# A change to a kernel

A Trainium2 kernel in raw Bass. Each change is traced through the code before it is run; then its result is given, and at the end why.

## The inputs

From the reference program:

~~~python
D_MODEL = 1024
BATCH = 1
SEQ = 256
DEPTH = 1
CHUNK = 64
LEFT_CHUNKS = 8
BAND = LEFT_CHUNKS + 1
ATTN_HEADS = 8
HEAD_DIM = 64
ATTN_WIDTH = ATTN_HEADS * HEAD_DIM
REL_MAX = 256
REL_SIZE = (CHUNK - 1) + REL_MAX + 1
SSM_WIDTH = D_MODEL // 2
SSM_GROUP = 16
SSM_GROUPS = SSM_WIDTH // SSM_GROUP
SSM_STATE = 64
DT_MIN = 0.001
DT_MAX = 0.1
N_BRANCHES = 2
IN_WIDTH = 3 * ATTN_WIDTH + SSM_WIDTH + N_BRANCHES * D_MODEL
N_EXPERTS = 32
TOP_K = 4
D_EXPERT = D_MODEL
SWIGLU_LIMIT = 7.0
SWIGLU_ALPHA = 1.702
EXPERT_BLOCK = 256
LN_EPS = 1e-5
DEEPNORM_ALPHA = (2 * DEPTH) ** 0.25
DEEPNORM_BETA = (8 * DEPTH) ** -0.25
NEG_INF = -1e30
kernel_name = "streaming_hybrid_relattn_s5_moe"
~~~

The reference program's inputs, by name, type and shape:

~~~text
x: float32 [1, 256, 1024]
ln_in_g: float32 [1024]
ln_in_b: float32 [1024]
w_in: float32 [1, 1024, 4096]
b_gate: float32 [1, 2048]
rel_bias: float32 [1, 8, 320]
lam_re: float32 [1, 32, 64]
lam_im: float32 [1, 32, 64]
log_dt: float32 [1, 32]
ssm_b_re: float32 [1, 32, 64, 16]
ssm_b_im: float32 [1, 32, 64, 16]
ssm_c_re: float32 [1, 32, 16, 64]
ssm_c_im: float32 [1, 32, 16, 64]
ssm_d: float32 [1, 512]
w_glu: float32 [1, 512, 1024]
w_up_attn: float32 [1, 512, 1024]
w_up_ssm: float32 [1, 512, 1024]
w_o: float32 [1, 1024, 1024]
ln1_g: float32 [1, 1024]
ln1_b: float32 [1, 1024]
router_w: float32 [1, 1024, 32]
router_b: float32 [1, 32]
w_gate_up: float32 [1, 32, 1024, 2048]
b_gate_up: float32 [1, 32, 2048]
w_down: float32 [1, 32, 1024, 1024]
b_down: float32 [1, 32, 1024]
ln2_g: float32 [1, 1024]
ln2_b: float32 [1, 1024]
~~~

## The kernel

This version passes the check below. Parts that the changes do not touch are left out, as marked.

~~~python
from contextlib import ExitStack
import numpy as np
import concourse.bass as bass
from concourse import mybir
F32 = mybir.dt.float32
I32 = mybir.dt.int32
U32 = mybir.dt.uint32
ALU = mybir.AluOpType
ACT = mybir.ActivationFunctionType
AX_X = mybir.AxisListType.X
P = 128
T = 256
TT = T // P
D = 1024
KD = D // P
AW = 512
KA = AW // P
HEADS, HD = 8, 64
CHUNK = 64
REL = 320
GS = 16
NST = 64
ST = 16
E = 32
# ... lines 25 to 27 left out
PAIRS = E // 2
# ... lines 29 to 33 left out
TWO_PI = 6.2831845
INV_2PI = float(1.0 / (2.0 * np.pi))
GELU_A, GELU_C = 0.044715, 0.7978845608028654
FAR = 1000.0
# ... lines 38 to 44 stand in the diff
        def sb(name, shape, dt=F32):
            return ctx.enter_context(nc.sbuf_tensor(name, shape, dt))
        def sem(name):
            return ctx.enter_context(nc.semaphore(name))
        gu_ring = sb("gu_ring", [P, 2, KD, 2 * D])
        dn_ring = sb("dn_ring", [P, KD, D])
        stream = [gu_ring[:, 0, 2 * s:2 * s + 2, :].rearrange("p a n -> p (a n)") for s in range(4)]
# ... lines 52 to 58 stand in the diff
        ct_raw = bc_raw[:, 512:1024].rearrange("p (r i c) -> p r i c", r=2, i=ST)
# ... lines 60 to 66 stand in the diff
        V = dn[:, 3072:4096].rearrange("p (a n) -> p a n", a=TT)
        relb = dn[:, 4096:6144].rearrange("p (h j) -> p h j", h=HEADS)
        CT = dn[:, 6144:7168].rearrange("p (r i c) -> p r i c", r=2, i=ST)
        uT = dn[:, 7168:8192].rearrange("p (b t) -> p b t", b=4)
# ... lines 71 to 75 left out
        wide = sb("wide", [P, 2048])
        s_re = wide[:, 0:1024].rearrange("p (i t) -> p i t", i=4)
# ... lines 78 to 84 stand in the diff
        sel4 = [wide[:, 1536:1792].rearrange("p (q c) -> p q c", q=4), wide[:, 1792:2048].rearrange("p (q c) -> p q c", q=4)]
# ... lines 86 to 92 stand in the diff
        actT = mid[:, 0:512].rearrange("p (k c) -> p k c", k=4)
        ysb = mid[:, 512:1024]
# ... lines 95 to 97 left out
        bdn = mid[:, 2048:3072]
        ln2_rows = [hT_mem[:, 1024:2048], mid[:, 2048:3072]]
        attnT_m = sb("attnT", [P, 1024])
        attnT = attnT_m[:, :].rearrange("p (j t) -> p j t", j=KA)
        GTz = attnT_m[:, :].rearrange("p (a f t) -> p a f t", a=2, f=2)
        consts = sb("consts", [P, O_END])
        ident = consts[:, O_ID:O_ID + 128]
# ... lines 105 to 111 stand in the diff
        gx = sb("gx", [P, TT, ROUNDS * E])
        decay = sb("decay", [P, ST])
        turn = sb("turn", [P, ST])
# ... lines 115 to 119 left out
        psums = sb("psums", [P, 2, HEADS])
# ... lines 121 to 124 left out
        ex = sb("ex", [P, TT, 8])
        mask = sb("mask", [P, TT, E])
# ... lines 127 to 133 stand in the diff
        ones = sb("ones", [P, P])
        ps = [ctx.enter_context(nc.psum_tensor(f"ps{i}", [P, 512], F32)) for i in range(8)]
        psA, psB, psY, psM = ps[4], ps[5], ps[6], ps[7]
        x_in = [sem(f"x_in{i}") for i in range(TT)]
        const_in, cols_in, bc_in, relb_in, rb_in = (sem(n) for n in ("const_in", "cols_in", "bc_in", "relb_in", "rb_in"))
        rw_in, lnin_in, ln1_in, bgu_in, bdn_in, ln2_in = (sem(n) for n in ("rw_in", "lnin_in", "ln1_in", "bgu_in", "bdn_in", "ln2_in"))
        w_loaded = [sem(f"w_loaded{s}") for s in range(4)]
        gu_loaded = [[sem(f"gu_loaded{a}_{k}") for k in range(KD)] for a in range(2)]
        dn_loaded = [sem(f"dn_loaded{j}") for j in range(4)]
        vec_chain, act_chain, pool_chain = sem("vec_chain"), sem("act_chain"), sem("pool_chain")
        xhat_ready, hT_psum, hT_act, hT_vec = sem("xhat_ready"), sem("hT_psum"), sem("hT_act"), sem("hT_vec")
# ... lines 145 to 153 stand in the diff
        mix_ready, wo_done, h1_ready, h1T_psum, h1T_act, h1T_vec = (sem(n) for n in ("mix_ready", "wo_done", "h1_ready", "h1T_psum", "h1T_act", "h1T_vec"))
        ln1_done = sem("ln1_done")
        logit_psum, top_ready, topexp, mask_ready, pos_psum, gd_ready, gdT_psum, gdT_ready = (
            sem(n) for n in ("logit_psum", "top_ready", "topexp", "mask_ready", "pos_psum", "gd_ready", "gdT_psum", "gdT_ready"))
        gd_zero, bdn_zero = sem("gd_zero"), sem("bdn_zero")
        gdT_used, var_ready, rstd_ready = sem("gdT_used"), sem("var_ready"), sem("rstd_ready")
        slots_ready, count_ready, pad_ready = sem("slots_ready"), sem("count_ready"), sem("pad_ready")
        gtz_zero = sem("gtz_zero")
        p_ready, gather_psum, xt_ready = sem("p_ready"), sem("gather_psum"), sem("xt_ready")
        sel_ready, gu_done, gu_used, dn_used = sem("sel_ready"), sem("gu_done"), sem("gu_used"), sem("dn_used")
        pg_ready, gt_psum, gt_ready = sem("pg_ready"), sem("gt_psum"), sem("gt_ready")
# ... lines 165 to 173 stand in the diff
        blocks += [w.rearrange("(k p) n -> p k n", p=P) for w in (w_glu, w_us, w_ua)]
        blocks += [w_o[:, c:c + 512].rearrange("(k p) n -> p k n", p=P) for c in (0, 512)]
# ... lines 176 to 182 stand in the diff
        def gu_src(e, k):
            return w_gu[e, k * P:(k + 1) * P, :]
        def dn_src(e, j):
            return w_dn[e, 2 * j * P:2 * (j + 1) * P, :].rearrange("(k p) n -> p k n", p=P)
        block = ctx.enter_context(nc.Block())
        @block.sync
# ... lines 189 to 195 stand in the diff
                for a in range(2):
                    ks = slice(a * nk // 2, (a + 1) * nk // 2)
                    sp.dma_start(dst[:, ks, :], src[:, ks, :]).then_inc(w_loaded[i % 4], 16)
            for tt in range(TT):
                sp.dma_start(h[:, tt, :], x[tt * P:(tt + 1) * P, :]).then_inc(x_in[tt], 16)
            load_block(0)
            sp.dma_start(bc_raw, bc_d).then_inc(bc_in, 16)
            for i in range(1, 4):
                load_block(i)
            for a in range(2):
                sp.dma_start(relb[CHUNK * a:CHUNK * a + CHUNK, :, :],
                             bass.AP(tensor=rel_bias.tensor, offset=0, ap=[[1, CHUNK], [REL, HEADS], [1, 256]])).then_inc(relb_in, 16)
            for i in range(4, len(blocks)):
                load_block(i)
            def load_gu(e, a, k):
                sp.dma_start(gu_ring[:, a, k, :], gu_src(e, k)).then_inc(gu_loaded[a][k], 16)
# ... lines 212 to 222 stand in the diff
            sp.wait_ge(proj_done, G_END)
            load_gu(0, 0, 4)
            load_gu(0, 0, 5)
            sp.wait_ge(mix_ready, KD)
            load_gu(1, 1, 6)
            load_gu(1, 1, 7)
            sp.wait_ge(wo_done, 3)
            load_gu(0, 0, 6)
            load_gu(0, 0, 7)
            sp.wait_ge(wo_done, 4)
# ... lines 233 to 272 left out
            for tt in range(TT):
                sp.wait_ge(out_ready, tt + 1)
                sp.dma_start(out[tt * P:(tt + 1) * P, :], h[:, tt, :]).then_inc(out_done, 16)
            sp.wait_ge(out_done, 16 * TT)
        @block.scalar
        def _(act):
            chain = [0]
            def link(ins):
                chain[0] += 1
                ins.then_inc(act_chain, 1)
                act.wait_ge(act_chain, chain[0])
# ... lines 284 to 296 stand in the diff
                link(act.activation(sinT[:, b], sinT[:, b], ACT.Sin, scale=TWO_PI))
                link(act.activation(cosT[:, b], cosT[:, b], ACT.Square))
                act.activation(cosT[:, b], cosT[:, b], ACT.Copy, scale=-2.0, bias=1.0).then_inc(table_ready, 1)
            for k in (0, 1, 4, 5):
# ... lines 301 to 306 stand in the diff
                src = bank_of(g)
# ... lines 308 to 318 stand in the diff
                    a, c = divmod(g - G_V, 2)
                    ins = act.activation(V[:, a, c * 256:(c + 1) * 256], src, ACT.Copy)
                else:
                    n = g - G_GATE
                    if n == 0:
                        act.wait_ge(ct_ready, 1)
                        act.wait_ge(bt_ready, 2)
                    ins = act.activation(gatesT[:, n, :], src, ACT.Sigmoid, bias=cols[:, C_GATE + n:C_GATE + n + 1])
                ins.then_inc(proj_act, 1)
# ... lines 328 to 336 left out
            for g in range(G_GATE + 4, G_GATE + 12):
# ... lines 338 to 344 stand in the diff
                a, Sx = ((0, S0), (1, S1))[i // 2]
# ... lines 346 to 354 stand in the diff
                act.activation(dst.rearrange("p h t -> p (h t)"), ps[2 + i][:, :], ACT.Copy).then_inc(pt_act, 1)
            for tt in range(TT):
                act.wait_ge(h1T_psum, 2 * tt + 2)
                act.activation(h1T[:, 4:8, tt * P:(tt + 1) * P], ps[2 * tt + 1][:, :].rearrange("p (k t) -> p k t", k=4), ACT.Copy).then_inc(h1T_act, 1)
# ... lines 359 to 365 stand in the diff
                act.activation(XT[:, 4 * i:4 * i + 4, :].rearrange("p k c -> p (k c)"), bank[:, :], ACT.Copy).then_inc(xt_ready, 1)
            def pair_work(it):
                for a in range(2):
                    n = it * 2 + a
                    act.wait_ge(xg_ready, n + 1)
                    act.activation(sig, xg, ACT.Sigmoid, scale=SWALPHA).then_inc(sig_ready, 1)
                    if a == 1:
                        act.wait_ge(gather_psum, it * 2 + 3)
                        act.activation(XT[:, 0:4, :].rearrange("p k c -> p (k c)"), psM[:, :], ACT.Copy).then_inc(xt_ready, 1)
                    act.wait_ge(gt_psum, n + 2)
                    act.activation(GTz[0:64, a, 0, :], psY[0:64, 0:256], ACT.Copy).then_inc(gt_ready, 1)
                    act.activation(GTz[64:128, a, 1, :], psY[64:128, 0:256], ACT.Copy).then_inc(gt_ready, 1)
                    act.wait_ge(at_psum, n + 1)
                    act.activation(actT[:, :, :].rearrange("p k c -> p (k c)"), psY[:, :], ACT.Copy).then_inc(at_ready, 1)
                    if a == 1:
                        act.wait_ge(gather_psum, it * 2 + 4)
                        act.activation(XT[:, 4:8, :].rearrange("p k c -> p (k c)"), psA[:, :], ACT.Copy).then_inc(xt_ready, 1)
# ... lines 383 to 393 left out
        def _(pool):
            chain = [0]
            def link(ins):
                chain[0] += 1
                ins.then_inc(pool_chain, 1)
                pool.wait_ge(pool_chain, chain[0])
            norms = [0]
            def inverse_deviation(tt):
# ... lines 402 to 408 stand in the diff
            for tt in range(TT):
                inverse_deviation(tt)
            pool.wait_ge(const_in, 16)
# ... lines 412 to 419 stand in the diff
            ci = lamw[:, 13, :].unsqueeze(2).to_broadcast([P, ST, GS])
# ... lines 421 to 430 left out
            ins.then_inc(ct_ready, 1)
            pool.wait_ge(pt_psum, 6)
            for r in range(2):
                pool.dma_start(rows[:, r, :], lnrows_d[r:r + 1, :].to_broadcast([P, D])).then_inc(lnin_in, 16)
            pool.memset(bdn[E:2 * E, :], 0.0).then_inc(bdn_zero, 1)
            pool.memset(bdn[2 * E:P, :], 0.0).then_inc(bdn_zero, 1)
            pool.dma_start(bdn[0:E, :], bdn_d).then_inc(bdn_in, 16)
            pool.wait_ge(bdn_zero, 2)
# ... lines 439 to 466 stand in the diff
            with pool.If(fullest > CAP):
                with pool.Fori(1, ROUNDS) as rnd:
# ... lines 469 to 475 left out
        def _(dve):
            chain = [0]
            def link(ins):
                chain[0] += 1
                ins.then_inc(vec_chain, 1)
                dve.wait_ge(vec_chain, chain[0])
# ... lines 482 to 554 left out
            def ssm_block(b):
                dve.wait_ge(table_ready, b + 1)
# ... lines 557 to 575 stand in the diff
                        dve.tensor_tensor_scan(zz[:, i], decay[:, n:n + 1].to_broadcast([P, T]), zz[:, i], 0.0,
                                               ALU.mult, ALU.add).then_inc(vec_chain, 1)
                        chain[0] += 1
                dve.wait_ge(vec_chain, chain[0])
# ... lines 580 to 582 left out
                dve.tensor_tensor(s_re, z_re, cs, ALU.mult).then_inc(vec_chain, 1)
                dve.tensor_tensor(tmp, z_im, sn, ALU.mult).then_inc(vec_chain, 1)
# ... lines 585 to 609 left out
            dve.tensor_tensor(gel, gel, uT, ALU.mult).then_inc(gelu_arg, 1)
# ... lines 611 to 613 left out
            for a, Sx in ((1, S1), (0, S0)):
                for c in range(2):
                    nk = CHUNK * (2 * a + c + 1)
# ... lines 617 to 625 stand in the diff
            dve.wait_ge(score_used, 12)
            for a, Sx in ((0, S0), (1, S1)):
                link(dve.tensor_reduce(negmax[:, a, :], Sx, AX_X, ALU.max))
# ... lines 629 to 644 stand in the diff
            for n in range(4):
                gated_ssm(n)
            for i in (0, 2, 4):
                dve.wait_ge(pt_psum, i + 1)
                dst = (PT0[:, 2 * i:2 * i + 2, :] if i < 4 else PT1[:, 4 * (i - 4):4 * (i - 4) + 4, :])
                dve.tensor_copy(dst.rearrange("p h t -> p (h t)"), ps[2 + i][:, :]).then_inc(pt_vec, 1)
            gated_ssm(4)
            gated_ssm(5)
            for i in range(2):
                dve.wait_ge(pv_psum, i + 1)
                dve.tensor_copy(attnT[:, 2 * i:2 * i + 2, :].rearrange("p j t -> p (j t)"), ps[2 + i][:, :]).then_inc(attn_ready, 1)
            gated_ssm(6)
            gated_ssm(7)
            for n in range(8):
                dve.wait_ge(proj_done, G_UA + n + 1)
# ... lines 660 to 666 stand in the diff
            def new_h(tt):
                norm_rows(tt, ln1_done, rows[:, 0, :], rows[:, 1, :])
                dve.wait_ge(ln1_done, tt + 1)
                dve.wait_ge(h1T_psum, 2 * tt + 1)
                dve.tensor_copy(h1T[:, 0:4, tt * P:(tt + 1) * P], ps[2 * tt][:, :].rearrange("p (k t) -> p k t", k=4)).then_inc(h1T_vec, 1)
# ... lines 672 to 725 left out
            def pair_work(it):
                for a in range(2):
                    n = it * 2 + a
                    dve.wait_ge(gt_psum, n + 1)
                    for tt in range(TT):
                        dve.tensor_scalar(PG[:, tt, :], slots, posx[:, tt, bass.ds(n, 1)], gx[:, tt, bass.ds(n, 1)],
                                          ALU.is_equal, ALU.mult).then_inc(pg_ready, 1)
                    if a == 0:
                        dve.wait_ge(gather_psum, it * 2 + 2)
                        next_rows(it + 1)
                    dve.wait_ge(gu_done, n + 3)
                    dve.tensor_scalar(xg, psA[:, :], LIMIT, None, ALU.min).then_inc(xg_ready, 1)
                    dve.tensor_scalar(xl, psB[:, :], LIMIT, -LIMIT, ALU.min, ALU.max).then_inc(ab_free, 1)
                    dve.wait_ge(xg_ready, n + 1)
                    dve.wait_ge(ab_free, n + 2)
                    dve.scalar_tensor_tensor(out=xl, in0=xl, scalar=1.0, in1=xg, op0=ALU.add, op1=ALU.mult).then_inc(lin_ready, 1)
                    dve.wait_ge(lin_ready, n + 1)
                    dve.wait_ge(sig_ready, n + 1)
                    dve.tensor_tensor(xl, xl, sig, ALU.mult).then_inc(act_ready, 1)
                    dve.wait_ge(dn_used, n * 4 + 4)
                    dve.tensor_copy(ysb, psY[:, :]).then_inc(y_ready, 1)
# ... lines 747 to 757 left out
            for tt in range(TT):
                dve.wait_ge(combined, 2 * E - 1 + tt)
                norm_rows(tt, out_ready, ln2_rows[0], ln2_rows[1], [ps[2 * tt + i][:, :] for i in range(2)])
        @block.tensor
        def _(pe):
            pe.wait_ge(const_in, 16)
            for tt in range(TT):
                pe.wait_ge(xhat_ready, tt + 1)
                for k in range(KD):
                    c = (k % 2) * 256 + tt * P
# ... lines 768 to 781 stand in the diff
                wv = stream[blk % 4].rearrange("p (k n) -> p k n", k=KD)
# ... lines 783 to 788 left out
            def inputs_of_states(b):
                if b == 0:
# ... lines 791 to 801 stand in the diff
                if b % 2:
                    pe.wait_ge(y_used, b)
                if b == 0:
                    pe.wait_ge(ct_ready, 1)
# ... lines 806 to 821 left out
            from_h(G_GATE + 4, 5)
# ... lines 823 to 848 stand in the diff
            for i in range(4):
                for hd in (2 * i, 2 * i + 1):
# ... lines 851 to 869 left out
                    ins.then_inc(pv_psum, 1)
# ... lines 871 to 879 stand in the diff
                wo = stream[blk % 4].rearrange("p (k n) -> p k n", k=KD)
# ... lines 881 to 890 left out
            def route(tt):
                pe.wait_ge(h1T_act, tt + 1)
                pe.wait_ge(h1T_vec, tt + 1)
# ... lines 894 to 899 stand in the diff
            out_projection(1, 0)
            transpose_h1(0)
            out_projection(1, 1, range(4))
# ... lines 903 to 913 stand in the diff
            pe.matmul(ps[6][:, E:2 * E], ones[:, :], mask[:, 0, :], start=True, stop=False)
            pe.matmul(ps[6][:, E:2 * E], upper, mask[:, 1, :], start=False, stop=True)
            pe.matmul(ps[6][:, 2 * E:3 * E], ones[:, :], mask[:, 0, :], start=True, stop=False)
            pe.matmul(ps[6][:, 2 * E:3 * E], ones[:, :], mask[:, 1, :], start=False, stop=True).then_inc(pos_psum, 1)
# ... lines 918 to 924 left out
            for tt in range(TT):
                pe.transpose(psB[:, 256 + tt * P:256 + (tt + 1) * P], Gd[:, tt, :], ident).then_inc(gdT_psum, 1)
# ... lines 927 to 943 stand in the diff
                for tt in range(TT):
# ... lines 945 to 951 stand in the diff
                        pe.wait_ge(xt_ready, it * 2 + 2)
                    pe.wait_ge(ab_free, n + 1)
                    for i, k in enumerate(K_ORDER):
                        pe.wait_ge(gu_loaded[a][k], it * 16 + 16)
                        for q in range(4):
                            bank, hf = (psA, psB)[q // 2], q % 2
                            ins = pe.matmul(bank[64 * hf:64 * hf + 64, :], XT[:, k, CAP * a:CAP * a + CAP], gu_ring[:, a, k, q * 512:(q + 1) * 512],
                                            start=(i == 0), stop=False, skip_group_check=True)
                        ins.then_inc(gu_used, 1)
                    pe.wait_ge(sel_ready, n + 1)
                    for q in range(4):
# ... lines 963 to 969 stand in the diff
                        ins = pe.transpose(psY[:, tt * P:(tt + 1) * P], PG[:, tt, :], ident)
                    ins.then_inc(gt_psum, 1)
                    if a == 0:
                        pe.wait_ge(p_ready, it * 4 + 8)
                        pe.wait_ge(xt_ready, it * 2 + 2)
                        gather(0, psM)
                    pe.wait_ge(act_ready, n + 1)
                    pe.wait_ge(gt_ready, n * 2 + 2)
                    for j in range(4):
                        ins = pe.transpose(psY[:, j * P:(j + 1) * P], xl[:, j * P:(j + 1) * P], ident)
                    ins.then_inc(at_psum, 1)
                    if a == 1:
                        gather(1, psA)
                    pe.wait_ge(at_ready, n + 1)
                    for i, j in enumerate(J_ORDER):
                        pe.wait_ge(dn_loaded[j], n * 16 + 16)
                        for k in (2 * j, 2 * j + 1):
                            for hf in range(2):
                                ins = pe.matmul(psY[64 * hf:64 * hf + 64, :], actT[:, k % 4, CAP * (k // 4):CAP * (k // 4) + CAP],
                                                dn_ring[:, k, hf * 512:(hf + 1) * 512], start=(i == 0 and k % 2 == 0), stop=(i == 3 and k % 2 == 1), skip_group_check=True)
# ... lines 990 to 996 stand in the diff
                with pe.Fori(1, ROUNDS) as rnd:
                    with pe.Fori(0, PAIRS) as pair:
# ... lines 999 to 1001 left out
def _consts():
    c = np.zeros((P, O_END), np.float32)
    c[:, O_ID:O_ID + 128] = np.eye(P)
    c[:, O_ALPHA:O_ALPHA + 128] = np.eye(P) * ALPHA
# ... lines 1006 to 1012 stand in the diff
    from concourse.bass_utils import run_bass_kernel_spmd
    a = {k: np.asarray(v) for k, v in inputs.items()}
# ... lines 1015 to 1032 left out
    ins, aps = {}, []
# ... lines 1034 to 1041 left out
~~~

## The check

Each version is built for the chip and then run in the instruction-level simulator with its race detector on. The run must end, and the outputs must be finite and agree with the reference within bounds. A version can fail by a data race, a semaphore race, a deadlock, NaN or inf, wrong values, a read of memory that it has not written, or a refusal by the build. The simulator fills memory that was never written with NaN and refuses most reads of bytes that still belong to an earlier tile. The race detector takes semaphore waits and drains, with what follows from them, as order. Queue order serves between TensorE's matmuls and transposes, except in the row-tile case below; on another engine it does not order a compute instruction's write after an earlier compute instruction's read, whatever the distance. It also counts as data races, when nothing orders them, two engines on one PSUM bank and 32-partition quadrant, reads included; two matmuls from different row tiles of one tiling mode into one bank and quadrant; and two Pool instructions in which different Q7 cores both read or both write the same 16 partitions, the cores being counted from each operand's start partition. A wait on an engine's compute instruction covers its earlier compute instructions. Most reads of SBUF or PSUM bytes last written under another tensor's name are refused, padding included.

## Change 1, to the kernel above

~~~diff
--- before.py
+++ after.py
@@ -38,7 +38,7 @@
 K_ORDER = [2, 3, 4, 5, 6, 7, 1, 0]
 J_ORDER = [1, 0, 2, 3]
 C_G, C_B, C_GATE, C_D, C_RE, C_IM, C_DT, C_END = 0, 8, 16, 32, 36, 52, 68, 84
-O_ID, O_UP, O_SLOT, O_TIME, O_MASK, O_ALPHA, O_END = 0, 128, 256, 384, 640, 648, 776
+O_ID, O_UP, O_SLOT, O_TIME, O_MASK, O_ALPHA, O_END = 0, 128, 256, 384, 640, 642, 770
 def trunk_and_moe(nc, x, w_in, w_glu, w_ua, w_us, w_o, w_gu, w_dn, rel_bias, router_w, router_b,
                   cols_d, bc_d, consts_d, lnrows_d, bgu_d, bdn_d, out):
     with ExitStack() as ctx:
@@ -52,7 +52,7 @@
         g1 = gu_ring[:, 1, :, :].rearrange("p k n -> p (k n)")
         cosT = g1[:, 0:4096].rearrange("p (b i t) -> p b i t", b=4, i=4)
         sinT = g1[:, 4096:8192].rearrange("p (b i t) -> p b i t", b=4, i=4)
-        BT = g1[:, 8192:12288].rearrange("p (r b m s) -> p r b m s", r=2, b=4, m=8)
+        BT = g1[:, 8192:9216].rearrange("p (r b m s) -> p r b m s", r=2, b=4, m=2)
         gatesT = g1[:, 12288:16384].rearrange("p (n t) -> p n t", n=16)
         bc_raw = g1[:, 12288:13312]
         bt_raw = bc_raw[:, 0:512].rearrange("p (r b s) -> p r b s", r=2, b=4)
@@ -60,7 +60,7 @@
         lamw = g1[:, 13312:13312 + 24 * ST].rearrange("p (n i) -> p n i", i=ST)
         ctw = g1[:, 14336:14336 + 1024].rearrange("p (r i c) -> p r i c", r=4, i=ST)
         dn = dn_ring[:, :, :].rearrange("p k n -> p (k n)")
-        QZ = dn[:, 0:2048].rearrange("p (h t) -> p h t", h=HEADS)
+        QT = dn[:, 0:1024].rearrange("p (j t) -> p j t", j=KA)
         KT = dn[:, 2048:3072].rearrange("p (j t) -> p j t", j=KA)
         PT0 = dn[:, 0:2048].rearrange("p (h t) -> p h t", h=HEADS)
         PT1 = dn[:, 2048:3072].rearrange("p (h t) -> p h t", h=HEADS)
@@ -78,7 +78,6 @@
         s_im = wide[:, 1024:2048].rearrange("p (i t) -> p i t", i=4)
         ssmT = wide[:, 0:1024].rearrange("p (b t) -> p b t", b=4)
         gel = wide[:, 1024:2048].rearrange("p (b t) -> p b t", b=4)
-        tmpg = [gel[:, i, :] for i in range(4)]
         h1T = wide[:, :].rearrange("p (k t) -> p k t", k=KD)
         xg, xl, sig = wide[:, 0:512], wide[:, 512:1024], wide[:, 1024:1536]
         Gd = wide[:, 0:TT * P].rearrange("p (a e) -> p a e", a=TT)
@@ -86,7 +85,9 @@
         mid = sb("mid", [P, 3072])
         z_re = mid[:, 0:1024].rearrange("p (i t) -> p i t", i=4)
         z_im = mid[:, 1024:2048].rearrange("p (i t) -> p i t", i=4)
+        z_both = mid[:, 0:2048].rearrange("p (r i t) -> p r i t", r=2, i=4)
         tmp = mid[:, 2048:3072].rearrange("p (i t) -> p i t", i=4)
+        tmp_both = mid[:, 2048:3072].rearrange("p (i r t) -> p i r t", i=2, r=2)
         S1 = mid[:, 0:2048].rearrange("p (h k) -> p h k", h=HEADS)
         S0 = mid[:, 2048:3072].rearrange("p (h k) -> p h k", h=HEADS)
         rows = mid[:, 0:2048].rearrange("p (r d) -> p r d", r=2)
@@ -105,7 +106,7 @@
         upper = consts[:, O_UP:O_UP + 128]
         slots = consts[:, O_SLOT:O_SLOT + 128]
         times = consts[:, O_TIME:O_TIME + 256]
-        gmask = consts[:, O_MASK:O_MASK + 8]
+        gmask = consts[:, O_MASK:O_MASK + 2]
         alpha_id = consts[:, O_ALPHA:O_ALPHA + 128]
         cols = sb("cols", [P, C_END])
         posx = sb("posx", [P, TT, ROUNDS * E + 2])
@@ -127,7 +128,7 @@
         rwb = sb("rwb", [P, E])
         cmax = sb("cmax", [P, 1])
         cint = sb("cint", [P, 1], I32)
-        rw = attnT_m[:, 0:256].rearrange("p (k e) -> p k e", k=KD)
+        rw = posx[:, :, :].rearrange("p a e -> p (a e)")[:, 0:KD * E].rearrange("p (k e) -> p k e", k=KD)
         oneh = attnT_m[:, 256:512].rearrange("p (a k e) -> p a k e", a=TT, k=TOPK)
         oneg = attnT_m[:, 512:768].rearrange("p (a k e) -> p a k e", a=TT, k=TOPK)
         GdT = attnT_m[:, 768:1024]
@@ -145,9 +146,10 @@
         dt_ready, lam_ready, decay_ready, turn_ready, sin_ready, coef_ready = (
             sem(n) for n in ("dt_ready", "lam_ready", "decay_ready", "turn_ready", "sin_ready", "coef_ready"))
         ang_ready, table_ready = sem("ang_ready"), sem("table_ready")
-        qz_zero, bt_ready, ct_ready, h_ready = sem("qz_zero"), sem("bt_ready"), sem("ct_ready"), sem("h_ready")
+        bt_ready, ct_ready, h_ready = sem("bt_ready"), sem("ct_ready"), sem("h_ready")
         proj_done, proj_act, proj_vec = sem("proj_done"), sem("proj_act"), sem("proj_vec")
         bu_psum, bu_used, s_ready, y_psum, y_used = (sem(n) for n in ("bu_psum", "bu_used", "s_ready", "y_psum", "y_used"))
+        glu_psum, glu_sig, glu_ready = sem("glu_psum"), sem("glu_sig"), sem("glu_ready")
         gelu_arg, gelu_sig, gelu_ready = sem("gelu_arg"), sem("gelu_sig"), sem("gelu_ready")
         score_psum, score_used, max_ready, exp_done, p_norm = (sem(n) for n in ("score_psum", "score_used", "max_ready", "exp_done", "p_norm"))
         pt_psum, pt_act, pt_vec, pv_psum, attn_ready = (sem(n) for n in ("pt_psum", "pt_act", "pt_vec", "pv_psum", "attn_ready"))
@@ -165,9 +167,9 @@
         xg_ready, ab_free, lin_ready, sig_ready, act_ready = (sem(n) for n in ("xg_ready", "ab_free", "lin_ready", "sig_ready", "act_ready"))
         at_psum, at_ready, y_ready = sem("at_psum"), sem("at_ready"), sem("y_ready")
         combined, out_ready, out_done = sem("combined"), sem("out_ready"), sem("out_done")
-        G_U, G_Q, G_K, G_V, G_GATE, G_GLU, G_US, G_UA, G_END = 0, 4, 8, 12, 16, 32, 40, 48, 56
-        after_block = [4, 8, 12, 16, 20, 24, 28, 32, 40, 48, 56]
-        B_WO = 11
+        G_U, G_Q, G_K, G_V, G_GATE, G_US, G_UA, G_END = 0, 4, 8, 12, 16, 32, 40, 48
+        B_GLU, B_US, B_UA, B_WO = 8, 9, 10, 11
+        used_up = [(proj_done, g) for g in (4, 8, 12, 16, 20, 24, 28, 32)] + [(glu_psum, 4)]
         def w_in_block(c0):
             return w_in[:, c0:c0 + 512].rearrange("(k p) n -> p k n", p=P)
         blocks = [w_in_block(c) for c in (1536, 0, 512, 1024, 2048, 2560, 3072, 3584)]
@@ -176,7 +178,7 @@
         def bank_of(g):
             return ps[g % 2][:, 0:T]
         def read_by_act(g):
-            return g < G_GLU or (g < G_US and g % 2 == 0)
+            return g < G_US
         def group_read(g):
             mine = [i for i in range(g + 1) if read_by_act(i) == read_by_act(g)]
             return (proj_act if read_by_act(g) else proj_vec), len(mine)
@@ -189,7 +191,7 @@
         def _(sp):
             def load_block(i):
                 if i >= 4:
-                    sp.wait_ge(proj_done, after_block[i - 4])
+                    sp.wait_ge(*used_up[i - 4])
                 src = blocks[i]
                 nk = src.shape[1]
                 dst = stream[i % 4].rearrange("p (k n) -> p k n", k=nk)
@@ -212,11 +214,16 @@
             def load_dn(e, j):
                 sp.dma_start(dn_ring[:, 2 * j:2 * j + 2, :], dn_src(e, j)).then_inc(dn_loaded[j], 16)
             sp.wait_ge(pv_psum, 2)
-            sp.wait_ge(proj_done, G_US)
+            sp.wait_ge(glu_psum, 4)
             for j in J_ORDER:
                 load_dn(0, j)
-            for k in K_ORDER[0:2] + [4, 5, 0, 1]:
+            for k in K_ORDER[0:2] + [4, 5]:
                 load_gu(1, 1, k)
+            sp.wait_ge(h_ready, 1)
+            for r in range(2):
+                sp.dma_start(rows[:, r, :], lnrows_d[2 + r:3 + r, :].to_broadcast([P, D])).then_inc(ln1_in, 16)
+            load_gu(1, 1, 0)
+            load_gu(1, 1, 1)
             sp.wait_ge(proj_done, G_UA)
             load_gu(0, 0, 2)
             load_gu(0, 0, 3)
@@ -284,13 +291,11 @@
             act.dma_start(cols[:, :], cols_d).then_inc(cols_in, 16)
             act.dma_start(consts[:, :], consts_d).then_inc(const_in, 16)
             act.dma_start(rwb[:, :], router_b.to_broadcast([P, E])).then_inc(rb_in, 16)
+            act.dma_start(rw, router_w.rearrange("(k p) e -> p k e", p=P)).then_inc(rw_in, 16)
             act.wait_ge(cols_in, 16)
             act.activation(lamw[:, 0, :], cols[:, C_DT:C_DT + ST], ACT.Exp).then_inc(dt_ready, 1)
             act.wait_ge(lam_ready, 1)
             act.activation(decay[:, :], lamw[:, 1, :], ACT.Exp).then_inc(decay_ready, 1)
-            act.wait_ge(turn_ready, 1)
-            act.activation(lamw[:, 5, :], turn[:, :], ACT.Sin, scale=TWO_PI).then_inc(sin_ready, 1)
-            act.activation(lamw[:, 6, :], turn[:, :], ACT.Sin, scale=TWO_PI / 2).then_inc(sin_ready, 1)
             def tables(b):
                 act.wait_ge(ang_ready, b + 1)
                 link(act.activation(cosT[:, b], sinT[:, b], ACT.Sin, scale=TWO_PI / 2))
@@ -301,6 +306,9 @@
                 act.wait_ge(hT_psum, k // 2 + 1)
                 act.activation(hT[:, k, :], ps[4 + k // 2][:, (k % 2) * T:(k % 2) * T + T], ACT.Identity,
                                bias=cols[:, C_B + k:C_B + k + 1], scale=cols[:, C_G + k:C_G + k + 1]).then_inc(hT_act, 1)
+            act.wait_ge(turn_ready, 1)
+            act.activation(lamw[:, 5, :], turn[:, :], ACT.Sin, scale=TWO_PI).then_inc(sin_ready, 1)
+            act.activation(lamw[:, 6, :], turn[:, :], ACT.Sin, scale=TWO_PI / 2).then_inc(sin_ready, 1)
             tables(0)
             def evac(g):
                 act.wait_ge(proj_done, g + 1)
@@ -308,11 +316,7 @@
                 if g < G_Q:
                     ins = act.activation(uT[:, g - G_U, :], src, ACT.Copy)
                 elif g < G_K:
-                    j = g - G_Q
-                    if j == 0:
-                        act.wait_ge(qz_zero, 1)
-                    act.activation(QZ[0:64, 2 * j, :], src[0:64, :], ACT.Copy, scale=HD ** -0.5)
-                    ins = act.activation(QZ[64:128, 2 * j + 1, :], src[64:128, :], ACT.Copy, scale=HD ** -0.5)
+                    ins = act.activation(QT[:, g - G_Q, :], src, ACT.Copy, scale=HD ** -0.5)
                 elif g < G_V:
                     ins = act.activation(KT[:, g - G_K, :], src, ACT.Copy)
                 elif g < G_GATE:
@@ -338,7 +342,7 @@
                 evac(g)
             act.wait_ge(gelu_arg, 1)
             act.activation(gel, gel, ACT.Sigmoid, scale=2.0 * GELU_C).then_inc(gelu_sig, 1)
-            for g in range(G_GATE + 12, G_GLU):
+            for g in range(G_GATE + 12, G_US):
                 evac(g)
             act.wait_ge(max_ready, 1)
             for i in range(4):
@@ -346,9 +350,9 @@
                 for hd in range(4 * (i % 2), 4 * (i % 2) + 4):
                     act.activation(Sx[:, hd, :], Sx[:, hd, :], ACT.Exp, bias=negmax[:, a, hd:hd + 1],
                                    accum_out=psums[:, a, hd:hd + 1]).then_inc(exp_done, 1)
-                g = G_GLU + 2 * i
-                act.wait_ge(proj_done, g + 1)
-                act.activation(tmpg[i], bank_of(g), ACT.Sigmoid).then_inc(proj_act, 1)
+            for i in range(2):
+                act.wait_ge(glu_psum, i + 1)
+                act.activation(gel[:, 2 * i:2 * i + 2, :].rearrange("p b t -> p (b t)"), ps[4 + i][:, :], ACT.Sigmoid).then_inc(glu_sig, 1)
             for i in (1, 3, 5):
                 act.wait_ge(pt_psum, i + 1)
                 dst = (PT0[:, 2 * i:2 * i + 2, :] if i < 4 else PT1[:, 4 * (i - 4):4 * (i - 4) + 4, :])
@@ -359,7 +363,7 @@
                 act.wait_ge(top_ready, tt + 1)
                 act.activation(ex[:, tt, 0:TOPK], top[:, tt, 0:TOPK], ACT.Exp, bias=topf[:, tt, 7:8],
                                accum_out=ex[:, tt, 4:5]).then_inc(topexp, 1)
-            act.wait_ge(gdT_psum, 2)
+            act.wait_ge(gdT_psum, TT)
             act.activation(GdT, psB[:, 256:512], ACT.Copy).then_inc(gdT_ready, 1)
             for i, bank in ((0, psM), (1, psA)):
                 act.wait_ge(gather_psum, i + 1)
@@ -402,7 +406,6 @@
                 norms[0] += 1
                 pool.wait_ge(var_ready, norms[0])
                 pool.tensor_tensor(rstd[:, tt:tt + 1], mv[:, tt, 1:2], half_power[:, :], ALU.pow).then_inc(rstd_ready, 1)
-            pool.memset(QZ, 0.0).then_inc(qz_zero, 1)
             pool.memset(ones[:, :], 1.0).then_inc(pad_ready, 1)
             link(pool.memset(CT, 0.0))
             link(pool.memset(half_power[:, :], -0.5))
@@ -412,8 +415,8 @@
             pool.wait_ge(bc_in, 16)
             for r in range(2):
                 for b in range(4):
-                    ins = pool.tensor_tensor(BT[:, r, b], bt_raw[:, r, b].unsqueeze(1).to_broadcast([P, 8, NST]),
-                                             gmask.unsqueeze(2).to_broadcast([P, 8, NST]), ALU.mult)
+                    ins = pool.tensor_tensor(BT[:, r, b], bt_raw[:, r, b].unsqueeze(1).to_broadcast([P, 2, NST]),
+                                             gmask.unsqueeze(2).to_broadcast([P, 2, NST]), ALU.mult)
                 ins.then_inc(bt_ready, 1)
             pool.wait_ge(coef_ready, 1)
             cr = lamw[:, 12, :].unsqueeze(2).to_broadcast([P, ST, GS])
@@ -439,28 +442,25 @@
             pool.wait_ge(lnin_in, 32)
             link(pool.tensor_tensor(h[:, :, :], h[:, :, :], rows[:, 0, :].unsqueeze(1).to_broadcast([P, TT, D]), ALU.mult))
             pool.tensor_tensor(h[:, :, :], h[:, :, :], rows[:, 1, :].unsqueeze(1).to_broadcast([P, TT, D]), ALU.add).then_inc(h_ready, 1)
-            pool.wait_ge(h_ready, 1)
-            for r in range(2):
-                pool.dma_start(rows[:, r, :], lnrows_d[2 + r:3 + r, :].to_broadcast([P, D])).then_inc(ln1_in, 16)
-            pool.wait_ge(proj_done, G_END)
-            pool.dma_start(rw, router_w.rearrange("(k p) e -> p k e", p=P)).then_inc(rw_in, 16)
             for tt in range(TT):
                 inverse_deviation(tt)
             pool.wait_ge(ln1_done, TT)
             pool.wait_ge(logit_psum, TT)
             pool.memset(Gd, 0.0).then_inc(gd_zero, 1)
             pool.dma_start(bgu, bgu_d).then_inc(bgu_in, 16)
-            pool.wait_ge(gdT_used, 4)
-            pool.memset(GTz, 0.0).then_inc(gtz_zero, 1)
-            for r in range(2):
-                pool.dma_start(ln2_rows[r], lnrows_d[4 + r:5 + r, :].to_broadcast([P, D])).then_inc(ln2_in, 16)
             def pair_work(it, pair):
                 for a in range(2):
                     n, e = it * 2 + a, pair * 2 + a
                     pool.wait_ge(gu_done, n + 1)
                     picked = ident.rearrange("p (q e) -> p q e", q=4)[:, :, bass.ds(e, 1)].to_broadcast([P, 4, CAP])
                     pool.tensor_tensor(sel4[a], picked, ones[:, 0:CAP].unsqueeze(1).to_broadcast([P, 4, CAP]), ALU.mult).then_inc(sel_ready, 1)
-            with pool.Fori(0, PAIRS) as it:
+            pair_work(0, 0)
+            pool.wait_ge(gdT_used, 1)
+            pool.memset(GTz[0:64, :, 1, :], 0.0).then_inc(gtz_zero, 1)
+            pool.memset(GTz[64:128, :, 0, :], 0.0).then_inc(gtz_zero, 1)
+            for r in range(2):
+                pool.dma_start(ln2_rows[r], lnrows_d[4 + r:5 + r, :].to_broadcast([P, D])).then_inc(ln2_in, 16)
+            with pool.Fori(1, PAIRS) as it:
                 pair_work(it, it)
             pool.wait_ge(count_ready, 1)
             fullest = pool.value_load(cint[0:1, 0:1], min_val=0, max_val=T)
@@ -557,19 +557,16 @@
                 dve.wait_ge(bu_psum, b + 1)
                 cs, sn = cosT[:, b], sinT[:, b]
                 for j in range(2):
-                    re = ps[2 + j][:, :].rearrange("p (i t) -> p i t", i=2)
-                    im = ps[4 + j][:, :].rearrange("p (i t) -> p i t", i=2)
                     v = slice(2 * j, 2 * j + 2)
-                    chain[0] += 4
-                    dve.tensor_tensor(z_re[:, v], re, cs[:, v], ALU.mult).then_inc(vec_chain, 1)
-                    dve.tensor_tensor(tmp[:, v], im, sn[:, v], ALU.mult).then_inc(vec_chain, 1)
-                    dve.tensor_tensor(z_im[:, v], im, cs[:, v], ALU.mult).then_inc(vec_chain, 1)
-                    dve.wait_ge(vec_chain, chain[0] - 1)
-                    dve.tensor_tensor(z_re[:, v], z_re[:, v], tmp[:, v], ALU.add).then_inc(vec_chain, 1)
+                    for i in (2 * j, 2 * j + 1):
+                        bu = ps[2 + i][:, :].rearrange("p (r t) -> p r t", r=2)
+                        dve.tensor_tensor(z_both[:, :, i], bu, cs[:, i].unsqueeze(1).to_broadcast([P, 2, T]), ALU.mult).then_inc(bu_used, 1)
+                        dve.tensor_tensor(tmp_both[:, i % 2], bu, sn[:, i].unsqueeze(1).to_broadcast([P, 2, T]), ALU.mult).then_inc(bu_used, 1)
+                    dve.wait_ge(bu_used, 8 * b + 4 * j + 4)
+                    chain[0] += 2
+                    dve.tensor_tensor(z_re[:, v], z_re[:, v], tmp_both[:, :, 1], ALU.add).then_inc(vec_chain, 1)
+                    dve.tensor_tensor(z_im[:, v], z_im[:, v], tmp_both[:, :, 0], ALU.subtract).then_inc(vec_chain, 1)
                     dve.wait_ge(vec_chain, chain[0])
-                    dve.tensor_tensor(tmp[:, v], re, sn[:, v], ALU.mult).then_inc(bu_used, 1)
-                    dve.wait_ge(bu_used, 2 * b + j + 1)
-                    link(dve.tensor_tensor(z_im[:, v], z_im[:, v], tmp[:, v], ALU.subtract))
                 for zz in (z_re, z_im):
                     for i in range(4):
                         n = 4 * b + i
@@ -617,9 +614,9 @@
                     q = slice(64 * c, 64 * c + 64)
                     rev = slice(nk - 1, None, -1)
                     for half in range(2 * (a + 1)):
-                        dve.wait_ge(score_psum, 4 * (1 - a) + half + 1 if a else 4 + half + 1)
+                        dve.wait_ge(score_psum, half // 2 + 1 if a else 3)
                         hs = 2 if a else 4
-                        hh = slice(hs * half, hs * half + hs)
+                        hh = slice(4 * (half // 2) + half % 2, 4 * (half // 2) + half % 2 + 2 * hs - 1, 2)
                         src = ps[2 + half] if a else ps[6 + half]
                         src = src[q, :].rearrange("p (h k) -> p h k", h=hs)[:, :, 0:nk]
                         dve.tensor_tensor(Sx[q, hh, 0:nk], src, relb[q, hh, rev], ALU.add).then_inc(score_used, 1)
@@ -629,16 +626,18 @@
             dve.tensor_scalar(negmax[:, :, :], negmax[:, :, :], -1.0, None, ALU.mult).then_inc(max_ready, 1)
             dve.wait_ge(gelu_sig, 1)
             dve.tensor_tensor(uT, uT, gel, ALU.mult).then_inc(gelu_ready, 1)
-            for i in range(4):
-                g = G_GLU + 2 * i + 1
-                dve.wait_ge(proj_done, g + 1)
-                dve.wait_ge(proj_act, G_GLU + i + 1)
-                dve.tensor_tensor(ssmT[:, i, :], bank_of(g), tmpg[i], ALU.mult).then_inc(proj_vec, 1)
+            def normalize(a, Sx):
+                dve.tensor_tensor(Sx, Sx, psums[:, a, :].unsqueeze(2).to_broadcast([P, HEADS, P * (a + 1)]), ALU.mult).then_inc(p_norm, 1)
             dve.wait_ge(exp_done, 2 * HEADS)
             link(dve.reciprocal(psums[:, :, :], psums[:, :, :]))
-            for a, Sx in ((0, S0), (1, S1)):
-                dve.tensor_tensor(Sx, Sx, psums[:, a, :].unsqueeze(2).to_broadcast([P, HEADS, P * (a + 1)]), ALU.mult).then_inc(p_norm, 1)
-            dve.wait_ge(proj_act, G_GLU + 4)
+            normalize(0, S0)
+            for i in range(2):
+                dve.wait_ge(glu_sig, i + 1)
+                dve.wait_ge(glu_psum, 2 + i + 1)
+                dve.tensor_tensor(ssmT[:, 2 * i:2 * i + 2, :].rearrange("p b t -> p (b t)"), ps[2 + i][:, :],
+                                  gel[:, 2 * i:2 * i + 2, :].rearrange("p b t -> p (b t)"), ALU.mult).then_inc(glu_ready, 1)
+            normalize(1, S1)
+            dve.wait_ge(proj_act, G_US)
             def gated_ssm(n):
                 dve.wait_ge(proj_done, G_US + n + 1)
                 dve.tensor_tensor(mixT[:, n, :], bank_of(G_US + n), gatesT[:, 8 + n, :], ALU.mult).then_inc(proj_vec, 1)
@@ -660,7 +659,7 @@
                 if n >= 2:
                     dve.wait_ge(mix_ready, n - 1)
                 dve.tensor_tensor(gel[:, n % 2, :], bank_of(G_UA + n), gatesT[:, n, :], ALU.mult).then_inc(proj_vec, 1)
-                dve.wait_ge(proj_vec, 4 + 8 + n + 1)
+                dve.wait_ge(proj_vec, 8 + n + 1)
                 dve.tensor_tensor(mixT[:, n, :], mixT[:, n, :], gel[:, n % 2, :], ALU.add).then_inc(mix_ready, 1)
             dve.wait_ge(h_ready, 1)
             dve.wait_ge(ln1_in, 32)
@@ -768,14 +767,14 @@
                     ins = pe.transpose(ps[4 + k // 2][:, c:c + P], h[:, tt, k * P:(k + 1) * P], ident)
                     if tt == TT - 1 and k % 2:
                         ins.then_inc(hT_psum, 1)
-            pe.wait_ge(hT_act, KD // 2)
-            pe.wait_ge(hT_vec, KD // 2)
             def project(g, blk, nk, lhs, rhs):
-                if g in (0, G_Q, G_K, G_V, G_GATE, G_GATE + 4, G_GATE + 8, G_GATE + 12, G_GLU, G_US, G_UA):
+                if g in (0, G_Q, G_K, G_V, G_GATE, G_GATE + 4, G_GATE + 8, G_GATE + 12, G_US, G_UA):
                     pe.wait_ge(w_loaded[blk % 4], 32 * (blk // 4 + 1))
                 if g >= 2:
                     pe.wait_ge(*group_read(g - 2))
                 for k in range(nk):
+                    if g == 0:
+                        pe.wait_ge(*((hT_act, hT_vec)[k // 2 % 2], 2 * (k // 4) + k % 2 + 1))
                     ins = pe.matmul(bank_of(g), lhs(k), rhs(k), start=(k == 0), stop=(k == nk - 1))
                 ins.then_inc(proj_done, 1)
             def from_h(g0, blk):
@@ -791,11 +790,12 @@
                     pe.wait_ge(bt_ready, 2)
                     pe.wait_ge(proj_act, 4)
                 else:
-                    pe.wait_ge(bu_used, 2 * b)
+                    pe.wait_ge(bu_used, 8 * b)
                 for r in range(2):
                     for i in range(4):
-                        ins = pe.matmul(ps[2 + 2 * r + i // 2][:, (i % 2) * 256:(i % 2) * 256 + 256],
-                                        BT[:, r, b, 2 * i:2 * i + 2, :].rearrange("p m s -> p (m s)"), uT[:, b, :], start=True, stop=True)
+                        q = slice(32 * i, 32 * i + 32)
+                        ins = pe.matmul(ps[2 + i][:, r * 256:r * 256 + 256],
+                                        BT[q, r, b].rearrange("p m s -> p (m s)"), uT[q, b, :], start=True, stop=True)
                 ins.then_inc(bu_psum, 1)
             def outputs_of_states(b):
                 pe.wait_ge(s_ready, b + 1)
@@ -823,26 +823,34 @@
             outputs_of_states(2)
             from_h(G_GATE + 8, 6)
             outputs_of_states(3)
-            pe.wait_ge(bu_used, 8)
-            for half in range(4):
-                for hd in range(2 * half, 2 * half + 2):
-                    ins = pe.matmul(ps[2 + half][:, (hd % 2) * 256:(hd % 2) * 256 + 256], QZ[:, hd, P:2 * P], KT[:, hd // 2, :], start=True, stop=True)
+            pe.wait_ge(bu_used, 32)
+            def score(hd, q, nk, dst):
+                c = slice(64 * (hd % 2), 64 * (hd % 2) + 64)
+                return pe.matmul(dst, QT[c, hd // 2, q], KT[c, hd // 2, 0:nk], start=True, stop=True)
+            for two in range(2):
+                for hd in range(4 * two, 4 * two + 4):
+                    c = hd // 2 % 2 * 256
+                    ins = score(hd, slice(P, 2 * P), 256, ps[2 + 2 * two + hd % 2][:, c:c + 256])
                 ins.then_inc(score_psum, 1)
             pe.wait_ge(y_used, 4)
-            for half in range(2):
-                for hd in range(4 * half, 4 * half + 4):
-                    ins = pe.matmul(ps[6 + half][:, (hd % 4) * P:(hd % 4) * P + P], QZ[:, hd, 0:P], KT[:, hd // 2, 0:P], start=True, stop=True)
-                ins.then_inc(score_psum, 1)
+            for hd in range(HEADS):
+                ins = score(hd, slice(0, P), P, ps[6 + hd % 2][:, hd // 2 * P:hd // 2 * P + P])
+            ins.then_inc(score_psum, 1)
             from_h(G_GATE + 12, 7)
-            wg = stream[8 % 4].rearrange("p (k n) -> p k n", k=KA)
+            wg = stream[B_GLU % 4].rearrange("p (k n) -> p k n", k=KA)
+            pe.wait_ge(w_loaded[B_GLU % 4], 32 * (B_GLU // 4 + 1))
             pe.wait_ge(gelu_ready, 1)
-            for i in range(4):
-                for g, c in ((G_GLU + 2 * i, AW + i * P), (G_GLU + 2 * i + 1, i * P)):
-                    project(g, 8, KA, lambda k: wg[:, k, c:c + P], lambda k: uT[:, k, :])
-            wu = stream[9 % 4].rearrange("p (k n) -> p k n", k=KA)
+            for bank, c0 in ((4, AW), (2, 0)):
+                for i in range(4):
+                    for k in range(KA):
+                        ins = pe.matmul(ps[bank + i // 2][:, (i % 2) * 256:(i % 2) * 256 + 256], wg[:, k, c0 + i * P:c0 + (i + 1) * P], uT[:, k, :],
+                                        start=(k == 0), stop=(k == KA - 1), skip_group_check=True)
+                    if i % 2:
+                        ins.then_inc(glu_psum, 1)
+            wu = stream[B_US % 4].rearrange("p (k n) -> p k n", k=KA)
             def up_ssm(n):
-                project(G_US + n, 9, KA, lambda k: wu[:, k, n * P:(n + 1) * P], lambda k: ssmT[:, k, :])
-            pe.wait_ge(proj_vec, 4)
+                project(G_US + n, B_US, KA, lambda k: wu[:, k, n * P:(n + 1) * P], lambda k: ssmT[:, k, :])
+            pe.wait_ge(glu_ready, 2)
             for n in range(4):
                 up_ssm(n)
             pe.wait_ge(p_norm, 2)
@@ -871,9 +879,9 @@
             up_ssm(6)
             up_ssm(7)
             pe.wait_ge(attn_ready, 2)
-            wa = stream[10 % 4].rearrange("p (k n) -> p k n", k=KA)
+            wa = stream[B_UA % 4].rearrange("p (k n) -> p k n", k=KA)
             for n in range(8):
-                project(G_UA + n, 10, KA, lambda k: wa[:, k, n * P:(n + 1) * P], lambda k: attnT[:, k, :])
+                project(G_UA + n, B_UA, KA, lambda k: wa[:, k, n * P:(n + 1) * P], lambda k: attnT[:, k, :])
             def out_projection(tt, hf, ks=range(KD)):
                 blk = B_WO + hf
                 pe.wait_ge(w_loaded[blk % 4], 32 * (blk // 4 + 1))
@@ -894,6 +902,9 @@
                 for k in range(KD):
                     ins = pe.matmul(ps[4 + tt][:, 0:E], h1T[:, k, tt * P:(tt + 1) * P], rw[:, k, :], start=(k == 0), stop=(k == KD - 1))
                 ins.then_inc(logit_psum, 1)
+            def start_sums(tt):
+                for hf in range(2):
+                    pe.matmul(ps[2 * tt + hf][:, :], alpha_id, h[:, tt, hf * 512:(hf + 1) * 512], start=True, stop=False, skip_group_check=True)
             pe.wait_ge(mix_ready, KD)
             out_projection(0, 0)
             out_projection(0, 1)
@@ -903,11 +914,9 @@
             pe.wait_ge(rw_in, 16)
             route(0)
             out_projection(1, 1, range(4, KD))
+            start_sums(0)
             transpose_h1(1)
             route(1)
-            for tt in range(TT):
-                for hf in range(2):
-                    pe.matmul(ps[2 * tt + hf][:, :], alpha_id, h[:, tt, hf * 512:(hf + 1) * 512], start=True, stop=False, skip_group_check=True)
             pe.wait_ge(mask_ready, TT)
             pe.wait_ge(pad_ready, 1)
             pe.matmul(ps[6][:, 0:E], upper, mask[:, 0, :], start=True, stop=True)
@@ -927,17 +936,18 @@
             pe.wait_ge(p_ready, 4)
             gather(0, psM)
             gather(1, psA)
-            pe.wait_ge(gdT_ready, 1)
-            pe.wait_ge(bdn_in, 16)
-            pe.wait_ge(bdn_zero, 2)
-            for tt in range(TT):
-                for hf in range(2):
-                    pe.matmul(ps[2 * tt + hf][:, :], GdT[:, tt * P:(tt + 1) * P], bdn[:, hf * 512:(hf + 1) * 512],
-                              start=False, stop=False, skip_group_check=True).then_inc(gdT_used, 1)
+            def bias_sums():
+                pe.wait_ge(gdT_ready, 1)
+                pe.wait_ge(bdn_in, 16)
+                pe.wait_ge(bdn_zero, 2)
+                for tt in range(TT):
+                    for hf in range(2):
+                        ins = pe.matmul(ps[2 * tt + hf][:, :], GdT[:, tt * P:(tt + 1) * P], bdn[:, hf * 512:(hf + 1) * 512],
+                                        start=False, stop=False, skip_group_check=True)
+                ins.then_inc(gdT_used, 1)
             pe.sem_inc(gu_done, 2)
             pe.sem_inc(gt_psum, 1)
             pe.wait_ge(bgu_in, 16)
-            pe.wait_ge(gtz_zero, 1)
             def combine(a, n):
                 pe.wait_ge(y_ready, n + 1)
                 pe.wait_ge(gt_ready, n * 2 + 2)
@@ -945,7 +955,7 @@
                     for hf in range(2):
                         ins = pe.matmul(ps[2 * tt + hf][:, :], GTz[:, a, hf, tt * P:(tt + 1) * P], ysb, start=False, stop=False, skip_group_check=True)
                     ins.then_inc(combined, 1)
-            def pair_work(it):
+            def pair_work(it, first=False):
                 for a in range(2):
                     n = it * 2 + a
                     if a == 0:
@@ -963,7 +973,12 @@
                         bank, hf = (psA, psB)[q // 2], q % 2
                         ins = pe.matmul(bank[64 * hf:64 * hf + 64, :], sel4[a][:, q, :], bgu, start=False, stop=True, skip_group_check=True)
                     ins.then_inc(gu_done, 1)
+                    if first and a == 0:
+                        start_sums(1)
+                        bias_sums()
                     if a == 1:
+                        if first:
+                            pe.wait_ge(gtz_zero, 2)
                         combine(0, n - 1)
                     pe.wait_ge(pg_ready, n * 2 + 2)
                     for tt in range(TT):
@@ -990,7 +1005,8 @@
                         ins.then_inc(dn_used, 1)
                     if a == 1:
                         combine(1, n)
-            with pe.Fori(0, PAIRS) as it:
+            pair_work(0, first=True)
+            with pe.Fori(1, PAIRS) as it:
                 pair_work(it)
             fullest = pe.value_load(cint[0:1, 0:1], min_val=0, max_val=T)
             with pe.If(fullest > CAP):
@@ -1006,7 +1022,7 @@
     c[:, O_UP:O_UP + 128] = np.triu(np.ones((P, P)), 1)
     c[:, O_SLOT:O_SLOT + 128] = np.tile(np.arange(CAP), 2)[None]
     c[:, O_TIME:O_TIME + 256] = np.arange(T)[None]
-    c[np.arange(P), O_MASK + np.arange(P) // GS] = 1
+    c[np.arange(P), O_MASK + np.arange(P) // GS % 2] = 1
     return c
 def kernel(**inputs):
     import concourse.bacc as bacc
~~~

### Trace

1. The hunks, in order.
- `O_ALPHA`, `O_END` become 642, 770; `gmask` is 2 wide, set from `// GS % 2`.
- `BT` shrinks to `g1[:, 8192:9216]`, m=2; `QZ` becomes `QT = dn[:, 0:1024]`; `qz_zero` goes.
- `tmpg` goes; views `z_both`, `tmp_both` come.
- `rw` moves into `posx`, loaded early from ScalarE.
- New `glu_psum`, `glu_sig`, `glu_ready`; groups renumbered; `used_up` gates block loads.
- SP takes the `ln1_in` loads behind `h_ready`.
- ScalarE: two Sin calls move later; GLU sigmoids read `ps[4]`, `ps[5]`; `gdT_psum` wait is `TT` = 2.
- Pool: first `pair_work` peeled; two half-partition `GTz` memsets.
- VectorE: `ssm_block`, score reads, GLU products, `proj_vec` counts.
- TensorE: per-k `hT` waits, row-tiled state and score matmuls, GLU in banks 4, 5, 2, 3, `start_sums`, `bias_sums`, peeled first pair.

2. Shapes and mask. `BT` needs 2·4·2·64 = 1024 columns and has them. Rows 32i..32i+31 have `p // 16` equal to 2i or 2i+1, so `% 2` picks the same two groups that `2 * i:2 * i + 2` picked. The products agree.

3. Does `rw` fit, and who else writes `posx`? `O_SLOT` holds `np.tile(np.arange(CAP), 2)` in 128 columns, so CAP = 64. `posx` has 2·(32·ROUNDS + 2) columns, at least 256 when ROUNDS ≥ 4. ROUNDS and the VectorE writes of `posx` are left out. The reads in `route` follow `pe.wait_ge(rw_in, 16)`, under the same tensor name.

4. `hT` waits for g = 0: k = 0, 1 wait `hT_act` 1, 2; k = 2, 3 `hT_vec` 1, 2; k = 4, 5 `hT_act` 3, 4; k = 6, 7 `hT_vec` 3, 4. ScalarE copies k in (0, 1, 4, 5), which matches. Where VectorE waits on the moved `sin_ready` is left out.

5. Row tiles in `inputs_of_states`. The Trainium skill, "TensorE: Matmul & The Clock Gate", puts tile positions at 0, 32, 64 and 96; `q` starts there for both operands. Tile i writes only `ps[2 + i]`, so no bank takes two row tiles. VectorE adds 2·2·2 = 8 to `bu_used` per block; block b waits `8 * b`, the scores wait 32. `tmp_both[:, :, 1]` is im·sin, added to `z_re`; `tmp_both[:, :, 0]` is re·sin, subtracted from `z_im`, as before. The j = 1 writes of `tmp_both` follow `dve.wait_ge(vec_chain, chain[0])`.

6. Scores. Even heads (rows 0:64) go to banks 2, 4, 6, odd heads (rows 64:128) to 3, 5, 7. For a = 1, `hh` is {0,2}, {1,3}, {4,6}, {5,7}, from banks 2..5 at columns 0 and 256, with waits 1, 1, 2, 2. For a = 0 it is {0,2,4,6} and {1,3,5,7}, with wait 3. `score_psum` totals 3 and `score_used` 8 + 4 = 12. Heads and banks line up.

7. GLU. Could it overwrite scores still being read? `gelu_ready` comes after `dve.wait_ge(score_used, 12)`, and TensorE waits on it. `glu_psum` 1, 2 mark banks 4, 5 and 3, 4 mark banks 2, 3; VectorE waits `glu_sig` i+1 and `glu_psum` 3+i. The two groups in a bank run one after the other. The later transposes wait `p_norm` 2, raised by `normalize(1, S1)` after both products, so banks 2..5 are free by then.

8. Counters. `blocks` has 13 entries, `used_up` the 9 for i = 4..12. Block 8 enters slot 0 after `proj_done` 20, block 12 after `glu_psum` 4. Groups 32 and 33 wait `proj_act` 31 and 32, group 34 waits `proj_vec` 1, and the attention loop waits 8 + n + 1. SP's `h_ready` depends on `pt_psum` 6 and Pool's loads, none of which needs a later SP load. `load_dn` overwrites `uT` only after `glu_psum` 4.

9. `start_sums(0)` writes `ps[0]`, `ps[1]` after `route(0)` waited `h1T_act` 1 and `h1T_vec` 1; the latter follows `dve.wait_ge(ln1_done, tt + 1)`. `start_sums(1)` follows `route(1)` likewise, and precedes `bias_sums`, so banks 2, 3 are started before the bias adds.

10. `GTz` by bytes. Index (a, f) sits at column 512a + 256f. The memsets cover f = 1 on partitions 0:64 and f = 0 on 64:128; ScalarE writes the other halves. `GdT` (768:1024) is read by `bias_sums` before `gdT_used` 1, and ScalarE's write there waits `gt_psum` 3. `combine(0, 0)` waits `gtz_zero` 2. No byte overlap is left unordered.

11. The same memsets against their Pool neighbours. `pool.memset(GTz[64:128, :, 0, :], 0.0)` starts at partition 64, so by the check's counting cores 0..3 write partitions 64..127. The `sel4[a]` writes start at partition 0, so cores 4..7 write those partitions. The Trainium skill, "GPSIMD Engine Reference", states that consecutive Pool instructions are no barrier between cores. Is a semaphore between them?
- `gu_done` starts at 2, so `pair_work(0, 0)` issues `sel4[0]` (`sel_ready` 1) and `sel4[1]` (`sel_ready` 2) at once.
- The only wait before the memsets is `pool.wait_ge(gdT_used, 1)`. It is raised in `bias_sums` at n = 0, where TensorE has waited `sel_ready` n + 1 = 1. That covers `sel4[0]` and not `sel4[1]`.
- After the memsets, trip it = 1 waits `gu_done` 3 (n = 2) and 4 (n = 3). TensorE raises both before `pe.wait_ge(gtz_zero, 2)`, and Pool never waits on `gtz_zero`.
- Only from n = 4, `gu_done` 5, does a wait cover the memset.

The old memset began at partition 0 and used the same cores as `sel4`. The comparable `bdn[2 * E:P, :]` memset is closed by `pool.wait_ge(bdn_zero, 2)` before the full-width write of `h`; the new one has no such line. Three `sel4` writes are unordered with it, on the same partitions through different cores. The memset on 0:64 keeps cores 0..3 and raises nothing.

12. Removed Pool waits: `h_ready` and `proj_done` `G_END` went with their DMAs. What follows is `inverse_deviation`, starting at partition 0 behind `var_ready`; VectorE keeps its own `h_ready` and `ln1_in` waits.

13. Weighing. Values, banks and counts hold in the printed lines. `posx` and `sin_ready` rest on omitted lines and decide nothing. The core conflict of step 11 follows from the semaphore chains and holds on every schedule; it would be missed only if the rule demanded shared bytes, which its wording does not. The forecast is a data race between the partition-64 `GTz` memset and the `sel4[1]` write.

Verdict before the run: it fails with a data race (chance of passing: 22 in 100).

### Result

The version failed with a data race.

~~~text
RaceCondition: Serialization hazard (Pool instruction with Q7 core 4 writing SBUF partitions 64-79 then Pool instruction with Q7 core 0 writing SBUF partitions 64-79): the earlier instruction is Pool instruction #41 and engine Pool is only synchronized with Pool instructions through #40 when the current instruction issues; two Q7 cores both reading, or both writing, the same 16 SBUF partitions at the same time can corrupt data and hang the Pool engine (seen on trn2 hardware). Make the Pool engine wait for the earlier instruction's completion before it issues the current one.
Earlier instruction:
I-1033 :  PL TensorTensor wait:S[gu_done]>=2 out=[dt.float32@wide_set+1792:[[2048, 128], [1, 256]]] in=[dt.float32@consts_set+1:[[770, 128], [32, 4], [0, 64]], dt.float32@ones_set:[[128, 128], [0, 4], [1, 64]]] op=AluOpType.mult  update:S[sel_ready]++1
Current instruction:
I-1036 :  PL Memset out=[dt.float32@attnT_set+65536:[[1024, 64], [512, 2], [1, 256]]] mode=Const constant=0  update:S[gtz_zero]++1
~~~

## Trying a fix

Step 11 found it: Pool instruction #41 is `sel4[1]` (core 4), the current one the `GTz` memset from partition 64 (core 0), and the wait reaches only #40. The repair needs a Pool wait for `sel_ready` 2 before the memset and, after it, `gtz_zero` 2 before the loop.

~~~diff
--- before.py
+++ after.py
@@ -457,6 +457,8 @@
             pair_work(0, 0)
             pool.wait_ge(gdT_used, 1)
+            pool.wait_ge(sel_ready, 2)
             pool.memset(GTz[0:64, :, 1, :], 0.0).then_inc(gtz_zero, 1)
             pool.memset(GTz[64:128, :, 0, :], 0.0).then_inc(gtz_zero, 1)
+            pool.wait_ge(gtz_zero, 2)
             for r in range(2):
                 pool.dma_start(ln2_rows[r], lnrows_d[4 + r:5 + r, :].to_broadcast([P, D])).then_inc(ln2_in, 16)
~~~

`sel_ready` 2 completes `sel4[1]` before either memset, and `gtz_zero` 2 completes both memsets before trips `it` = 1 write `sel4` again. Neither wait can deadlock: `sel4[1]` needs only `gu_done` 2, given by `sem_inc`, and the memsets need nothing further. No count changes. The remaining risk is a fault hidden behind the first, in the peeled pair, in the `start_sums(1)` and `bias_sums` accumulation, or in omitted lines; it is moderate to small. Chance of passing: 87 in 100.

The patched version passed the check.

The run confirms that the two waits together clear the reported race and that no further fault shows, though the patched version was not run on a chip. The patch cures the fault with completion waits. It gives up the overlap of the memsets with `sel4[1]` and with issuing the `ln2_rows` DMAs; `pool.wait_ge(gtz_zero, 2)` could stand after those DMAs. Neither wait was run alone, so the need for the second is unproven.

## Why change 1 failed

The rule comes from the check: two Pool instructions in which different Q7 cores write the same 16 partitions need a completion wait or an explicit drain between them, the cores being counted from each operand's start partition. Before the change, one memset cleared `GTz` from partition 0, on the same cores as the `sel4` writes.

The message says this can corrupt data and hang Pool on trn2. The Trainium skill, "GPSIMD Engine Reference", agrees that consecutive Pool instructions are no barrier between cores.

The trace in hindsight. Step 11 decided it and named the reported pair. Its second claim, that the `sel4` writes at n = 2 and n = 3 are also unordered with the memset, was not run alone; the patched version closes it with `pool.wait_ge(gtz_zero, 2)`. The doubt in step 13 is settled: the rule needs no shared bytes, since the pair lies in `wide` and `attnT`. Steps 3 and 4 rested on left-out lines (ROUNDS, the `posx` writes, the `sin_ready` wait); the patched version leaves that code unchanged and passes, which clears them for the check. The pass also shows that the two memsets, on disjoint partitions, need no wait between them for the check.

To carry over. When a change adds or moves a Pool instruction, or removes a Pool wait, count the cores from each operand's start partition. Wherever different cores both read or both write the same 16 partitions, even in different tensors, check that a wait on the completion of the earlier instruction or of a later Pool compute instruction, or an explicit drain, separates the two. Of Pool's compute instructions, a wait on another engine's semaphore covers only those whose completion that engine had waited for, directly or through other engines, before its increment, and the Pool compute instructions earlier than those.
